# A change to a kernel

A Trainium2 kernel in Tile for eight cores. Each change is traced through the code before it is run; then its result is given, and at the end why.

## The inputs

From the reference program:

~~~python
D_MODEL = 1024
BATCH = 1
SEQ = 512
DEPTH = 2
N_META = 16
CHUNK = 64
SUB = 16
RET_HEADS = 4
RET_DK = 128
RET_DV = 128
GLA_HEADS = 4
GLA_DK = 64
GLA_DV = 128
GLA_GATE_RANK = 16
GLA_TAU = 16.0
D_FF = 2816
CONV_W = 3
ROPE_BASE = 10000.0
EPS = 1e-6
RET_QK = RET_HEADS * RET_DK
RET_V = RET_HEADS * RET_DV
GLA_QK = GLA_HEADS * GLA_DK
GLA_V = GLA_HEADS * GLA_DV
D_MIX = RET_V + GLA_V
IN_SPLITS = (RET_QK, RET_QK, RET_V, RET_V, GLA_QK, GLA_QK, GLA_V, GLA_V, GLA_GATE_RANK)
IN_WIDTH = 2 * RET_QK + 2 * RET_V + 2 * GLA_QK + 2 * GLA_V + GLA_GATE_RANK
kernel_name = "hybrid_retention_gla_convffn"
_drawn_inputs = setup_float32
def setup_float32(seed: int = 0) -> dict:
    key = jax.random.key(0)
    ks = jax.random.split(key, 18)
    nrm = lambda k, shape, s: jax.random.normal(k, shape, jnp.float32) * s
    gain = lambda k, shape: 1.0 + 0.02 * jax.random.normal(k, shape, jnp.float32)
    return {
        "x": nrm(ks[0], (BATCH, SEQ, D_MODEL), 1.0),
        "meta_tokens": nrm(ks[1], (N_META, D_MODEL), 1.0),
        "pre_mix_norm": gain(ks[2], (DEPTH, D_MODEL)),
        "w_in": nrm(ks[3], (DEPTH, D_MODEL, IN_WIDTH), D_MODEL ** -0.5),
        "gla_gate_w2": nrm(ks[4], (DEPTH, GLA_GATE_RANK, GLA_QK), GLA_GATE_RANK ** -0.5),
        "gla_gate_b": nrm(ks[5], (DEPTH, GLA_QK), 0.1),
        "ret_norm_w": gain(ks[6], (DEPTH, RET_V)),
        "gla_norm_w": gain(ks[7], (DEPTH, GLA_V)),
        "w_out": nrm(ks[8], (DEPTH, D_MIX, D_MODEL), D_MIX ** -0.5),
        "post_mix_norm": gain(ks[9], (DEPTH, D_MODEL)),
        "pre_ffn_norm": gain(ks[10], (DEPTH, D_MODEL)),
        "ffn_up": nrm(ks[11], (DEPTH, D_MODEL, 2 * D_FF), D_MODEL ** -0.5),
        "ffn_conv_w": nrm(ks[12], (DEPTH, CONV_W, 2 * D_FF), CONV_W ** -0.5),
        "ffn_conv_b": nrm(ks[13], (DEPTH, 2 * D_FF), 0.02),
        "ffn_down": nrm(ks[14], (DEPTH, D_FF, D_MODEL), D_FF ** -0.5),
        "post_ffn_norm": gain(ks[15], (DEPTH, D_MODEL)),
    }
def setup_float32(seed=0):
    import zlib
    import numpy as np
    out = dict(_drawn_inputs(seed))
    spreads = {}
    factors = {'ret_norm_w': 2.885, 'gla_norm_w': 3.08, 'post_ffn_norm': 2.822}
    for name, (base, spread) in spreads.items():
        noise = np.random.default_rng([zlib.crc32(name.encode()), seed]).standard_normal(out[name].shape)
        drawn = base * np.exp(spread * noise) if base else spread * noise
        out[name] = __import__('jax').numpy.asarray(drawn.astype(out[name].dtype))
    for name, factor in factors.items():
        out[name] = (out[name] * factor).astype(out[name].dtype)
    return out
def setup_inputs():
    return {k: jnp.asarray(v).astype(jnp.bfloat16) for k, v in setup_float32(0).items()}
~~~

## The kernel

This version passes the check below.

~~~python
import numpy as np
import ml_dtypes
from concourse import mybir
import concourse.bass as bass
BF = mybir.dt.bfloat16
F32 = mybir.dt.float32
ACT = mybir.ActivationFunctionType
ALU = mybir.AluOpType
GROUPS = [list(range(8))]
D = 1024
L = 528
DFF = 2816
FT = [128, 128, 96]
EPS = 1e-6
def input_shard_spec():
    return {}
def _tables():
    bf = ml_dtypes.bfloat16
    ident = np.eye(128, dtype=np.float32)
    perm = np.zeros((128, 128), np.float32)
    for m in range(128):
        perm[(m + 64) % 128, m] = 1.0
    mask = np.zeros((128, 64), np.float32)
    for p in range(128):
        mask[p, (p % 64):] = 1.0
    j = np.arange(64)[:, None]
    cols = []
    for t in range(64):
        cols.append((j <= t).astype(np.float32) - (j <= 16 * (t // 16) + 7))
    for a in range(4):
        for t in range(16 * (a + 1)):
            cols.append((j <= 16 * a + 7).astype(np.float32) - (j <= t))
    for t in range(64):
        cols.append((j <= 63).astype(np.float32) - (j <= t))
    for t in range(64):
        cols.append((j <= t).astype(np.float32))
    mx = np.concatenate(cols, axis=1)
    mx = np.concatenate([mx, mx], axis=0)
    jm = np.arange(128)[:, None]
    cols = [(jm <= t).astype(np.float32) - (jm <= 7) for t in range(16)]
    cols += [(jm <= 7).astype(np.float32) - (jm <= t) for t in range(16)]
    cols += [(jm <= 15).astype(np.float32) - (jm <= t) for t in range(16)]
    mm = np.concatenate(cols, axis=1)
    mm[16:] = 0.0
    sel = np.concatenate([(jm < 64).astype(np.float32), (jm >= 64).astype(np.float32)], axis=1)
    common = np.concatenate([ident, perm, mask, mx, mm, sel], axis=1).astype(bf)
    half = 64
    inv = (10000.0 ** (-np.arange(half, dtype=np.float32) / half)).astype(np.float32)
    ang = np.arange(L, dtype=np.float32)[None, :] * inv[:, None]
    c, s = np.cos(ang), np.sin(ang)
    rope = np.zeros((8, 128, 2 * L), np.float32)
    scal = np.zeros((8, 128, 4), np.float32)
    zb = np.zeros((8, 2, 128), np.float32)
    for core in range(8):
        if core < 4:
            rope[core, :64, :L] = c
            rope[core, 64:, :L] = c
            rope[core, :64, L:] = -s
            rope[core, 64:, L:] = s
            scal[core, :, 0] = 128.0 ** -0.5
            scal[core, :, 1] = 1.0
            g = 1.0 - 2.0 ** (-5.0 - core)
            g16 = g ** 16
            z0 = np.log(g16 / (1.0 - g16))
            hi = np.float32(np.float32(z0).astype(bf))
            zb[core, 0, :] = hi
            zb[core, 1, :] = z0 - hi
        else:
            rope[core, :, :L] = 1.0
            scal[core, :64, 0] = 64.0 ** -0.5
            scal[core, :, 2] = 1.0
        scal[core, :, 3] = float(core == 0)
    return common, rope.astype(bf), scal, zb.astype(bf)
def kernel(tc, ins, outs):
    nc = tc.nc
    out = outs[0]
    common, rope, scal, zb = _tables()
    t_common = nc.inline_tensor(common, name="t_common")
    t_rope = nc.inline_tensor(rope, name="t_rope")
    t_scal = nc.inline_tensor(scal, name="t_scal")
    t_zb = nc.inline_tensor(zb, name="t_zb")
    pid = nc.partition_id()
    f = pid // 4
    h = pid - f * 4
    q_off = nc.s_assert_within(pid * 128 + f * 1792 - f * pid * 64, 0, 2304, skip_runtime_bounds_check_because="pid in range(8)")
    k_off = nc.s_assert_within(pid * 128 + 512 + f * 1536 - f * pid * 64, 0, 2560, skip_runtime_bounds_check_because="pid in range(8)")
    v_off = nc.s_assert_within(pid * 128 + 1024 + f * 1024, 0, 2944, skip_runtime_bounds_check_because="pid in range(8)")
    g_off = nc.s_assert_within(pid * 128 + 1536 + f * 1024, 0, 3456, skip_runtime_bounds_check_because="pid in range(8)")
    h64 = nc.s_assert_within(h * 64, 0, 192, skip_runtime_bounds_check_because="pid in range(8)")
    h128 = nc.s_assert_within(h * 128, 0, 384, skip_runtime_bounds_check_because="pid in range(8)")
    f_off = nc.s_assert_within(pid * 352, 0, 2464, skip_runtime_bounds_check_because="pid in range(8)")
    x_off = nc.s_assert_within(pid * 66, 0, 462, skip_runtime_bounds_check_because="pid in range(8)")
    a_off = nc.s_assert_within(pid * 66 + ((8 - pid) // 8) * 16 - 16, 0, 446, skip_runtime_bounds_check_because="pid in range(8)")
    p1 = nc.s_assert_within(pid, 0, 7, skip_runtime_bounds_check_because="pid in range(8)")
    import contextlib
    with contextlib.ExitStack() as es:
        cp = es.enter_context(tc.sbuf_pool(name="const", bufs=1))
        wp = es.enter_context(tc.sbuf_pool(name="wts", bufs=2))
        rp = es.enter_context(tc.sbuf_pool(name="row", bufs=1))
        mp = es.enter_context(tc.sbuf_pool(name="mix", bufs=1))
        sp = es.enter_context(tc.sbuf_pool(name="small", bufs=1))
        ap = es.enter_context(tc.sbuf_pool(name="xch", bufs=1))
        def dep(a, b, cls):
            tc.add_manual_dep(a.ins, b.ins.name, mybir.DependencyInfo(cls, mybir.DependencyReason.DATA), reason="order")
        NOSYNC, SYNC = mybir.DependencyClass.NoSync, mybir.DependencyClass.Sync
        tab = {"cur": None, "acts": []}
        def preload(name):
            p = nc.scalar.preload_act_table_set(name)
            for a in tab["acts"]:
                dep(p, a, NOSYNC)
            tab["cur"], tab["acts"] = p, []
        def act(*a, **kw):
            r = nc.scalar.activation(*a, **kw)
            if tab["cur"] is not None:
                dep(r, tab["cur"], NOSYNC)
            tab["acts"].append(r)
            return r
        xb = cp.tile([50, D], BF, name="xb")
        nc.sync.dma_start(xb[:], ins["x"][0, bass.ds(x_off, 50), :])
        xa = cp.tile([16, D], BF, name="xa")
        nc.sync.dma_start(xa[:], ins["x"][0, bass.ds(a_off, 16), :])
        com = cp.tile([128, 722], BF, name="com")
        nc.scalar.dma_start(com[:, 0:128], t_common[:, 0:128])
        mt = cp.tile([16, D], BF, name="mt")
        nc.scalar.dma_start(mt[:], ins["meta_tokens"][:, :])
        sc = cp.tile([128, 4], F32, name="scal")
        nc.scalar.dma_start(sc[:], t_scal[bass.ds(p1, 1), :, :].rearrange("o p c -> (o p) c"))
        preload("natural_log_exp_and_others")
        ident, perm, mask = com[:, 0:128], com[:, 128:256], com[:, 256:320]
        mx, mm, sel = com[:, 320:672], com[:, 672:720], com[:, 720:722]
        vrow = cp.tile([64, 128], BF, name="vrow")
        for i, nm in enumerate(("pre_mix_norm", "post_mix_norm", "pre_ffn_norm", "post_ffn_norm")):
            nc.gpsimd.dma_start(vrow[16 * i:16 * i + 16, :], ins[nm][:, :].rearrange("l (k p) -> (l k) p", p=128))
        crow = cp.tile([52, 128], BF, name="crow")
        nc.vector.memset(crow[:], 0.0)
        w2l = cp.tile([34, 2, 128], BF, name="w2l")
        nc.vector.memset(w2l[:], 0.0)
        zbt = cp.tile([34, 128], BF, name="zbt")
        nc.vector.memset(zbt[:], 0.0)
        nc.gpsimd.dma_start(w2l[0:16, :, 0:64], ins["gla_gate_w2"][:, :, bass.ds(h64, 64)].rearrange("l r c -> r l c"))
        nc.gpsimd.dma_start(w2l[32:33, :, 0:64], ins["gla_gate_b"][:, bass.ds(h64, 64)].unsqueeze(0))
        nc.gpsimd.dma_start(zbt[32:34, :], t_zb[bass.ds(p1, 1), :, :].rearrange("o p c -> (o p) c"))
        rp_t = cp.tile([128, 2 * L], BF, name="rope")
        wtiles = [{}, {}]
        def gated(ins_, gate):
            if gate is not None:
                dep(ins_, gate, SYNC)
        def load_wi(l, gate=None, gate2=None, mid=None):
            wi = wp.tile([128, 8, 528], BF, name="wi")
            win = ins["w_in"]
            gated(nc.sync.dma_start(wi[:, :, 512:528], win[l, :, 3584:3600].rearrange("(k p) c -> p k c", p=128)), gate)
            wtiles[l]["wi"] = wi
            def part(j, off, g):
                gated(nc.sync.dma_start(wi[:, :, 128 * j:128 * j + 128],
                                        win[l, :, bass.ds(off, 128)].rearrange("(k p) c -> p k c", p=128)), g)
            part(0, q_off, gate)
            part(1, k_off, gate)
            rest = lambda g: (part(2, v_off, g), part(3, g_off, g))
            if mid is None:
                rest(gate)
            return rest
        def load_wo(l, gate=None):
            wo = wp.tile([128, 8, D], BF, name="wo")
            for j in range(4):
                gated(nc.sync.dma_start(wo[:, 2 * j:2 * j + 2, :],
                                        ins["w_out"][l, 256 * j:256 * j + 256, :].rearrange("(k p) c -> p k c", p=128)), gate)
            wtiles[l]["wo"] = wo
        def load_ffn(l, gate=None):
            up = wp.tile([128, 8, 704], BF, name="up")
            for a in range(2):
                for kh_ in range(2):
                    gated(nc.sync.dma_start(up[:, 4 * kh_:4 * kh_ + 4, 352 * a:352 * a + 352],
                                            ins["ffn_up"][l, 512 * kh_:512 * kh_ + 512, bass.ds(f_off + a * DFF, 352)]
                                            .rearrange("(k p) c -> p k c", p=128)), gate)
            dn = wp.tile([128, 3, D], BF, name="dn")
            dsrc = ins["ffn_down"]
            gated(nc.sync.dma_start(dn[:, 0:2, :], dsrc[l, bass.ds(f_off, 256), :].rearrange("(i p) c -> p i c", p=128)), gate)
            gated(nc.sync.dma_start(dn[0:96, 2, :], dsrc[l, bass.ds(f_off + 256, 96), :]), gate)
            wtiles[l]["up"], wtiles[l]["dn"] = up, dn
        wi_rest = load_wi(0, mid=True)
        def load_conv(gate):
            cw = ins["ffn_conv_w"][:, :, :].rearrange("l w (a f) -> l a w f", a=2)
            cbs = ins["ffn_conv_b"][:, :].rearrange("l (a f) -> l a f", a=2)
            for l in range(2):
                for a in range(2):
                    r = 6 * (2 * l + a)
                    gated(nc.sync.dma_start(crow[r:r + 6, :], cw[l, a, :, bass.ds(f_off, 256)].rearrange("w (i p) -> w i p", p=128)), gate)
                    r = 24 + 3 * (2 * l + a)
                    gated(nc.sync.dma_start(crow[r:r + 3, 0:96], cw[l, a, :, bass.ds(f_off + 256, 96)]), gate)
            for l in range(2):
                gated(nc.sync.dma_start(crow[36 + 4 * l:40 + 4 * l, :], cbs[l, :, bass.ds(f_off, 256)].rearrange("a (i p) -> a i p", p=128)), gate)
                gated(nc.sync.dma_start(crow[44 + 2 * l:46 + 2 * l, 0:96], cbs[l, :, bass.ds(f_off + 256, 96)]), gate)
            gated(nc.sync.dma_start(crow[48:50, :], ins["ret_norm_w"][:, bass.ds(h128, 128)]), gate)
            gated(nc.sync.dma_start(crow[50:52, :], ins["gla_norm_w"][:, bass.ds(h128, 128)]), gate)
        ones = cp.tile([128, 128], BF, name="ones")
        nc.vector.memset(ones[:], 1.0)
        zer = cp.tile([128, 320], BF, name="zer")
        nc.vector.memset(zer[:], 0.0)
        epst = cp.tile([128, 1], F32, name="epst")
        nc.vector.memset(epst[:], EPS)
        A2 = cp.tile([128, 4, 128], BF, name="A2")
        nc.vector.memset(A2[:], 0.0)
        hT = rp.tile([128, 8, 66], F32, name="hT")
        hbf = rp.tile([128, 8, 66], BF, name="hbf")
        hw = rp.tile([128, 8, 66], BF, name="hw")
        nv = cp.tile([128, 64], BF, name="nv")
        cv = cp.tile([128, 52], F32, name="cv")
        hw_ = cp.tile([128, 2], F32, name="hnw")
        fid = cp.tile([16, 32], BF, name="fid")
        nc.vector.tensor_scalar_mul(fid[:, 0:16], ident[0:16, 0:16], sc[0:16, 3:4])
        nc.vector.tensor_sub(fid[:, 16:32], ident[0:16, 0:16], fid[:, 0:16])
        with tc.psum_pool(name="ps0", bufs=1) as pp:
            xT = pp.tile([128, 8, 128], F32, name="xT")
            for k in range(8):
                ks = slice(128 * k, 128 * k + 128)
                nc.tensor.matmul(xT[:, k, 16:66], xb[:, ks], ident[0:50, 0:50], start=True, stop=True)
            for k in range(8):
                ks = slice(128 * k, 128 * k + 128)
                nc.tensor.matmul(xT[:, k, 0:16], mt[:, ks], fid[:, 0:16], start=True, stop=False)
                nc.tensor.matmul(xT[:, k, 0:16], xa[:, ks], fid[:, 16:32], start=False, stop=True)
            nc.vector.tensor_copy(hT[:], xT[:, :, 0:66])
            vT = pp.tile([128, 64], BF, name="vT")
            nc.tensor.transpose(vT[:], vrow[:], ident[0:64, 0:64])
            nc.vector.tensor_copy(nv[:], vT[:])
        def late_setup():
            with tc.psum_pool(name="ps1", bufs=1) as pp:
                cT = pp.tile([128, 52], BF, name="cT")
                nc.tensor.transpose(cT[:], crow[:], ident[0:52, 0:52])
                nc.vector.tensor_copy(cv[:], cT[:])
            hd = sp.tile([128, 2], F32, name="hd")
            nc.vector.tensor_sub(hd[:], cv[:, 48:50], cv[:, 50:52])
            nc.vector.scalar_tensor_tensor(hw_[:], hd[:], sc[:, 1:2], cv[:, 50:52], ALU.mult, ALU.add)
        def prep(l):
            w2 = cp.tile([34, 128], BF, name=f"w2_{l}")
            nc.vector.scalar_tensor_tensor(w2[:], w2l[:, l, :], sc[0:34, 2:3], zbt[:], ALU.mult, ALU.add)
            wtiles[l]["w2"] = w2
            wi = wtiles[l]["wi"]
            wz = wp.tile([128, 8, 128], BF, name="wz")
            wgs = mp.tile([16, 8, 128], BF, name="wgs")
            with tc.psum_pool(name=f"pz{l}", bufs=1) as pp:
                wg = pp.tile([16, 8, 128], BF, name="wg")
                for k in range(8):
                    nc.tensor.transpose(wg[:, k, :], wi[:, k, 512:528], ident)
                nc.vector.tensor_copy(wgs[:], wg[:])
                wzp = pp.tile([128, 8, 128], F32, name="wzp")
                for k in range(8):
                    nc.tensor.matmul(wzp[:, k, :], wgs[:, k, :], w2[0:16, :], start=True, stop=True)
                nc.vector.tensor_copy(wz[:], wzp[:])
            wtiles[l]["wz"] = wz
        def centre(l):
            wi = wtiles[l]["wi"]
            rs = sp.tile([128, 8], F32, name="rs")
            nc.vector.reduce_sum(rs[:], wi[:, :, 256:384], axis=mybir.AxisListType.X)
            rs2 = sp.tile([128, 8], F32, name="rs2")
            nc.vector.tensor_scalar(rs2[:], rs[:], sc[:, 1:2], 1.0 / 128.0, ALU.mult, ALU.mult)
            nc.vector.tensor_sub(wi[:, :, 256:384], wi[:, :, 256:384], rs2[:].unsqueeze(2).to_broadcast([128, 8, 128]))
        def conv_col(l, a, w, i):
            if w < 3:
                c = 6 * (2 * l + a) + 2 * w + i if i < 2 else 24 + 3 * (2 * l + a) + w
            else:
                c = 36 + 4 * l + 2 * a + i if i < 2 else 44 + 2 * l + a
            return cv[0:FT[i], c:c + 1]
        def bk(ap66):
            return ap66.unsqueeze(1).to_broadcast([128, 8, 66])
        def bw(col8):
            return col8.unsqueeze(2).to_broadcast([128, 8, 66])
        hss = {}
        last = {}
        def colsum(pp, tag, t):
            ms = pp.tile([128, 66], F32, name=tag)
            for k in range(8):
                last["pe"] = nc.tensor.matmul(ms[:], ones[:], t[:, k, :], start=(k == 0), stop=(k == 7))
            return ms
        def rsq(src, tag, dt_, more=()):
            ln = sp.tile([128, 66], F32, name="ln" + tag)
            act(ln[:], src, ACT.Ln, bias=epst[:], scale=1.0 / D)
            res = []
            for i, d in enumerate((dt_,) + tuple(more)):
                r = sp.tile([128, 66], d, name=f"r{tag}{i}")
                act(r[:], ln[:], ACT.Exp, scale=-0.5)
                res.append(r)
            return res
        def warm(pp, n):
            t = pp.tile([128, 512], F32, name="warm", tag="warm")
            for i in range(n):
                mmi = nc.tensor.matmul(t[:], com[:, 0:128], com[:, 0:512], start=True, stop=True)
                dep(mmi, last["pe"], NOSYNC)
                last["pe"] = mmi
        def send(hw2, r):
            hn = sp.tile([128, 8, 66], BF, name="hn")
            evs = [ap.tile([128, 4, 8, 66], BF, name=f"ev{j}") for j in range(2)]
            for j in range(2):
                last["hn"] = nc.vector.tensor_mul(hn[:, 4 * j:4 * j + 4], hw2[:, 4 * j:4 * j + 4],
                                                  r[:].unsqueeze(1).to_broadcast([128, 4, 66]))
            with tc.collective(replica_groups=GROUPS, shared_outs=[e[:] for e in evs], sems=2) as cc:
                incs = []
                for j in range(2):
                    incs.append(cc.remote_dma_broadcast_einops(
                        evs[j][:], hn[:, 4 * j:4 * j + 4], remote_sem=cc.sems[j], repeat="R p k f -> S p k R f"))
                for j in range(2):
                    cc.wait_inc(cc.sems[j], incs[j], acquire=[evs[j][:]])
            return evs
        def residual(pp, y, w1, w2):
            sq = sp.tile([128, 8, 66], BF, name="sq")
            nc.scalar.activation(sq[:], y, ACT.Square)
            yw = sp.tile([128, 8, 66], BF, name="yw")
            nc.vector.tensor_mul(yw[:], y, bw(w1))
            m1 = colsum(pp, "ms1", sq)
            if w2 is None:
                (r1,) = rsq(m1[:], "a", F32)
                t = sp.tile([128, 8, 66], F32, name="yt")
                for j in range(2):
                    k4 = slice(4 * j, 4 * j + 4)
                    nc.vector.tensor_mul(t[:, k4], yw[:, k4], r1[:].unsqueeze(1).to_broadcast([128, 4, 66]))
                    nc.vector.tensor_add(hbf[:, k4], hT[:, k4], t[:, k4])
                return None
            r1, r1b = rsq(m1[:], "a", F32, (BF,))
            yq = sp.tile([128, 8, 66], BF, name="yq")
            nc.gpsimd.tensor_mul(yq[:], yw[:], yw[:])
            hy = sp.tile([128, 8, 66], BF, name="hy")
            nc.vector.tensor_mul(hy[:], hbf[:], yw[:])
            m2 = colsum(pp, "ms2", hy)
            yww = sp.tile([128, 8, 66], BF, name="yww")
            nc.vector.tensor_mul(yww[:], yw[:], bw(w2))
            m3 = colsum(pp, "ms3", yq)
            a1 = sp.tile([128, 66], F32, name="a1")
            nc.vector.scalar_tensor_tensor(a1[:], m2[:], 2.0, r1[:], ALU.mult, ALU.mult)
            c1 = sp.tile([128, 66], F32, name="cc1")
            nc.vector.tensor_add(c1[:], a1[:], hss["t"][:])
            t2 = sp.tile([128, 8, 66], BF, name="t2r")
            nc.vector.tensor_mul(t2[:], yww[:], bk(r1b[:]))
            hw2 = sp.tile([128, 8, 66], BF, name="hw2")
            b0 = sp.tile([128, 66], F32, name="b0")
            nc.vector.tensor_mul(b0[:], m3[:], r1[:])
            b1 = sp.tile([128, 66], F32, name="b1")
            nc.vector.tensor_mul(b1[:], b0[:], r1[:])
            s = sp.tile([128, 66], F32, name="hss", tag="hssB" if hss.get("i") else "hssA")
            hss["i"] = not hss.get("i")
            nc.vector.tensor_add(s[:], b1[:], c1[:])
            nc.vector.tensor_add(hw2[:], hw[:], t2[:])
            hss["t"] = s
            (r2,) = rsq(s[:], "b", BF)
            warm(pp, 12)
            evs = send(hw2, r2)
            t = sp.tile([128, 8, 66], F32, name="yt")
            nc.vector.tensor_mul(t[:], yw[:], bk(r1[:]))
            nc.vector.tensor_add(hT[:], hT[:], t[:])
            return evs
        def next_w(w):
            nc.gpsimd.tensor_copy(hbf[:], hT[:])
            nc.gpsimd.tensor_mul(hw[:], hT[:], bw(w))
        def first_norm(pp):
            w = nv[:, 0:8]
            sq = sp.tile([128, 8, 66], BF, name="sq")
            nc.scalar.activation(sq[:], hT[:], ACT.Square)
            nc.vector.tensor_mul(hw[:], hT[:], bw(w))
            m = colsum(pp, "ms1", sq)
            s = sp.tile([128, 66], F32, name="hss", tag="hssB")
            nc.vector.tensor_copy(s[:], m[:])
            hss["t"] = s
            (r,) = rsq(m[:], "b", BF)
            return send(hw, r)
        def evk(evs, k):
            return evs[k // 4][:, k % 4].rearrange("p r f -> p (r f)")
        H = ((0, 272), (272, 528))
        def mixer(l, evs):
            W = wtiles[l]
            wi, w2, wo, wz = W["wi"], W["w2"], W["wo"], W["wz"]
            mrg = mp.tile([128, 8, 66], BF, name="mrg")
            mrf = mrg[:].rearrange("p a b -> p (a b)")
            with tc.psum_pool(name=f"pm{l}", bufs=8) as pp:
                def bank(name, shape, dt_=F32):
                    return pp.tile(shape, dt_, name=name, tag="b")
                def tk(c0, n):
                    return slice(16 + 64 * c0, 16 + 64 * (c0 + n))
                def pj(ts, col, k0, k1):
                    for t, (a, b) in zip(ts, H):
                        for k in range(k0, k1):
                            nc.tensor.matmul(t[:, 0:b - a], wi[:, k, col:col + 128], evk(evs, k)[:, a:b], start=(k == 0), stop=(k == 7))
                def two(name):
                    return [bank(f"{name}{i}", [128, 512]) for i in range(2)]
                zps = [bank("zA", [128, 3, 128]), bank("zB", [128, 2, 128])]
                slots = [(0, 0), (0, 1), (0, 2), (1, 0), (1, 1)]
                def zmm(k0, k1):
                    for s_, (t, i) in enumerate(slots):
                        a = 16 + 128 * (s_ - 1) if s_ else 0
                        for k in range(k0, k1):
                            nc.tensor.matmul(zps[t][:, i, :], evk(evs, k)[:, a:a + 128], wz[:, k, :], start=(k == 0), stop=False)
                        if k1 == 8:
                            nc.tensor.matmul(zps[t][:, i, :], ones[32:34, :], w2[32:34, :], start=False, stop=True)
                q = two("q")
                for s_, (t, i) in enumerate(slots):
                    a = 16 + 128 * (s_ - 1) if s_ else 0
                    for k in range(8):
                        nc.tensor.matmul(zps[t][:, i, :], evk(evs, k)[:, a:a + 128], wz[:, k, :], start=(k == 0), stop=False)
                    nc.tensor.matmul(zps[t][:, i, :], ones[32:34, :], w2[32:34, :], start=False, stop=True)
                az = mp.tile([128, 5, 128], F32, name="az")
                tz = mp.tile([128, 5, 128], F32, name="tz")
                la = mp.tile([128, 5, 128], F32, name="la")
                lhi = mp.tile([128, 5, 128], BF, name="lhi")
                llo = mp.tile([128, 5, 128], BF, name="llo")
                for zp, ss in zip(zps, (slice(0, 3), slice(3, 5))):
                    nc.scalar.activation(az[:, ss], zp[:], ACT.Abs)
                    nc.vector.tensor_scalar(tz[:, ss], zp[:], 0.0, -144.0, ALU.min, ALU.max)
                    act(az[:, ss], az[:, ss], ACT.Exp, scale=-1.0)
                    act(az[:, ss], az[:, ss], ACT.Ln, bias=1.0)
                    nc.vector.tensor_sub(lhi[:, ss], tz[:, ss], az[:, ss])
                    nc.vector.tensor_sub(la[:, ss], tz[:, ss], az[:, ss])
                    nc.vector.tensor_sub(llo[:, ss], la[:, ss], lhi[:, ss])
                pj(q, 0, 0, 8)
                kk = two("k")
                pj(kk, 128, 0, 8)
                qb = mp.tile([128, L], BF, name="qb")
                kb = mp.tile([128, L], BF, name="kb")
                for t, (a, b) in zip(q, H):
                    nc.scalar.copy(qb[:, a:b], t[:, 0:b - a])
                for t, (a, b) in zip(kk, H):
                    nc.vector.tensor_scalar_mul(kb[:, a:b], t[:, 0:b - a], sc[:, 0:1])
                ee = mp.tile([128, 8, 352], BF, name="ee")
                em = mp.tile([128, 48], BF, name="em")
                dec = mp.tile([128, 8], F32, name="dec")
                def decay(c):
                    i, rows = 1 + c // 2, slice(64 * (c % 2), 64 * (c % 2) + 64)
                    X = bank("X", [128, 352])
                    nc.tensor.matmul(X[:], lhi[rows, i, :], mx[rows, :], start=True, stop=False)
                    nc.tensor.matmul(X[:], llo[rows, i, :], mx[rows, :], start=False, stop=True)
                    act(ee[:, c, :], X[:], ACT.Exp, scale=1.0 / 16)
                qr = mp.tile([128, L], BF, name="rrq")
                kr = mp.tile([128, L], BF, name="rrk")
                def rope_(src, dst, half, tag):
                    a, b = H[half]
                    t1 = mp.tile([128, 272], BF, name="t1" + tag)
                    nc.gpsimd.tensor_mul(t1[:, 0:b - a], src[:, a:b], rp_t[:, a:b])
                    rps = bank("rps", [128, 512])
                    nc.tensor.matmul(rps[:, 0:b - a], perm, src[:, a:b], start=True, stop=True)
                    t2 = mp.tile([128, 272], BF, name="t2" + tag)
                    nc.vector.tensor_mul(t2[:, 0:b - a], rps[:, 0:b - a], rp_t[:, L + a:L + b])
                    nc.vector.tensor_add(dst[:, a:b], t1[:, 0:b - a], t2[:, 0:b - a])
                qh = mp.tile([128, 8, 64], BF, name="qh")
                kh = mp.tile([128, 8, 160], BF, name="kh")
                kt = mp.tile([128, L], BF, name="kt")
                qt = mp.tile([128, 8, 64], BF, name="qt")
                qm = mp.tile([128, 16], BF, name="qm")
                km = mp.tile([128, 16], BF, name="km")
                offs = [0, 16, 48, 96]
                def x4(ap, hf):
                    return ap[:, tk(4 * hf, 4)].rearrange("p (c j) -> p c j", j=64)
                def apply(hf):
                    cs = slice(4 * hf, 4 * hf + 4)
                    nc.gpsimd.tensor_mul(x4(kt, hf), x4(kr, hf), ee[:, cs, 224:288])
                    if hf == 0:
                        nc.vector.tensor_mul(kt[:, 0:16], kr[:, 0:16], em[:, 32:48])
                    for a in range(4):
                        w = 16 * (a + 1)
                        nc.vector.tensor_mul(kh[:, cs, offs[a]:offs[a] + w], x4(kr, hf)[:, :, 0:w],
                                             ee[:, cs, 64 + offs[a]:64 + offs[a] + w])
                    nc.vector.tensor_mul(qh[:, cs], x4(qr, hf), ee[:, cs, 0:64])
                    if hf == 0:
                        nc.vector.tensor_mul(km[:], kr[:, 0:16], em[:, 16:32])
                        nc.vector.tensor_mul(qm[:], qr[:, 0:16], em[:, 0:16])
                    nc.vector.tensor_mul(qt[:, cs], x4(qr, hf), ee[:, cs, 288:352])
                for hf in range(2):
                    rope_(kb, kr, hf, f"k{hf}")
                    rope_(qb, qr, hf, f"q{hf}")
                    if hf == 0:
                        Xm = bank("Xm", [128, 64])
                        nc.tensor.matmul(Xm[:, 0:48], lhi[0:16, 0, :], mm[0:16, :], start=True, stop=False)
                        nc.tensor.matmul(Xm[:, 0:48], llo[0:16, 0, :], mm[0:16, :], start=False, stop=True)
                        act(em[:], Xm[:, 0:48], ACT.Exp, scale=1.0 / 16)
                    for c in range(4 * hf, 4 * hf + 4):
                        decay(c)
                    apply(hf)
                Xd = bank("Xd", [128, 8])
                for i in range(4):
                    nc.tensor.matmul(Xd[:, 2 * i:2 * i + 2], lhi[:, 1 + i, :], sel, start=True, stop=False)
                    nc.tensor.matmul(Xd[:, 2 * i:2 * i + 2], llo[:, 1 + i, :], sel, start=False, stop=True)
                act(dec[:], Xd[:], ACT.Exp, scale=1.0 / 16)
                v = bank("v", [128, 4, 128])
                for i in range(4):
                    for k in range(8):
                        nc.tensor.matmul(v[:, i, :], evk(evs, k)[:, tk(2 * i, 2)], wi[:, k, 256:384], start=(k == 0), stop=(k == 7))
                vb = mp.tile([128, 4, 128], BF, name="vb")
                nc.scalar.copy(vb[:], v[:])
                vm = bank("vm", [128, 128])
                for k in range(8):
                    nc.tensor.matmul(vm[0:16, :], evk(evs, k)[:, 0:16], wi[:, k, 256:384], start=(k == 0), stop=(k == 7))
                vmb = mp.tile([16, 128], BF, name="vmb")
                nc.scalar.copy(vmb[:], vm[0:16, :])
                ktm = bank("ktm", [128, 128], BF)
                nc.tensor.transpose(ktm[0:16, :], kt[:, 0:16], ident)
                ktmb = mp.tile([16, 128], BF, name="ktmb")
                nc.scalar.copy(ktmb[:], ktm[0:16, :])
                ktb = mp.tile([128, 4, 128], BF, name="ktb")
                kvm = bank("kvm", [128, 128])
                nc.tensor.matmul(kvm[:], ktmb[:], vmb[:], start=True, stop=True)
                S = sp.tile([128, 128], F32, name="S", tag="S0")
                nc.vector.tensor_copy(S[:], kvm[:])
                sts = []
                kvs = [bank("kv", [128, 4, 128]) for _ in range(2)]
                for hf in range(2):
                    ktp = bank("ktp", [128, 2, 128], BF)
                    for ii in range(2):
                        nc.tensor.transpose(ktp[:, ii, :], kt[:, tk(4 * hf + 2 * ii, 2)], ident)
                    nc.scalar.copy(ktb[:, 2 * hf:2 * hf + 2, :], ktp[:])
                    for cc_ in range(4):
                        c = 4 * hf + cc_
                        if c < 7:
                            i, rows = c // 2, slice(64 * (c % 2), 64 * (c % 2) + 64)
                            nc.tensor.matmul(kvs[c % 2][:, c // 2, :], ktb[rows, i, :], vb[rows, i, :], start=True, stop=True)
                    for cc_ in range(4):
                        c = 4 * hf + cc_
                        Sb = mp.tile([128, 128], BF, name=f"Sb{c}")
                        nc.scalar.copy(Sb[:], S[:])
                        sts.append(Sb)
                        if c < 7:
                            S2 = sp.tile([128, 128], F32, name="S", tag=f"S{(c + 1) % 2}")
                            nc.vector.scalar_tensor_tensor(S2[:], S[:], dec[:, c:c + 1], kvs[c % 2][:, c // 2, :], ALU.mult, ALU.add)
                            S = S2
                for hf in range(2):
                    at = bank("at", [128, 3, 64])
                    nw = 192 if hf == 0 else 128
                    nc.tensor.matmul(at[:].rearrange("p a b -> p (a b)")[:, 0:nw], zer[:, 0:128], zer[:, 0:nw], start=True, stop=True)
                    for ii in range(2):
                        for a in range(4):
                            for qd in range(2):
                                for j in range(2):
                                    c = 4 * hf + 2 * ii + j
                                    n = 16 * a + 8 * (qd + 1)
                                    t0 = 16 * a + 8 * qd
                                    nc.tensor.matmul(at[64 * j:64 * j + n, ii, t0:t0 + 8], kh[:, c, offs[a]:offs[a] + n],
                                                     qh[:, c, t0:t0 + 8], start=True, stop=True)
                    if hf == 0:
                        for qd in range(2):
                            n = 8 * (qd + 1)
                            nc.tensor.matmul(at[0:n, 2, 8 * qd:8 * qd + 8], km[:, 0:n], qm[:, 8 * qd:8 * qd + 8], start=True, stop=True)
                        am = mp.tile([16, 16], BF, name="am")
                        nc.vector.tensor_mul(am[:], at[0:16, 2, 0:16], mask[0:16, 0:16])
                    for j in range(2):
                        ps_ = slice(64 * j, 64 * j + 64)
                        nc.vector.tensor_mul(A2[ps_, 2 * hf:2 * hf + 2, 64 * j:64 * j + 64], at[ps_, 0:2, :],
                                             mask[ps_, :].unsqueeze(1).to_broadcast([64, 2, 64]))
                g = two("g")
                pj(g, 384, 0, 8)
                gsw = mp.tile([128, L], BF, name="gsw")
                gc = mp.tile([128, L], BF, name="gc")
                ge = mp.tile([128, L], F32, name="ge")
                gs = mp.tile([128, L], BF, name="gs")
                for t, (a, b) in zip(g, H):
                    nc.vector.tensor_scalar_max(gc[:, a:b], t[:, 0:b - a], -80.0)
                act(ge[:], gc[:], ACT.Exp, scale=-1.0)
                act(ge[:], ge[:], ACT.Ln, bias=1.0)
                act(gs[:], ge[:], ACT.Exp, scale=-1.0)
                nc.gpsimd.tensor_mul(gsw[:], gc[:], gs[:])
                for hf, (lo_, hi_) in enumerate(H):
                    n = hi_ - lo_
                    o = bank("o", [128, 512])
                    base = 16 if hf == 0 else 0
                    if hf == 0:
                        nc.tensor.matmul(o[:, 0:16], vmb[:], am[:], start=True, stop=True)
                    for ii in range(2):
                        i = 2 * hf + ii
                        p0 = base + 128 * ii
                        nc.tensor.matmul(o[:, p0:p0 + 128], vb[:, i, :], A2[:, i, :], start=True, stop=False)
                        for j in range(2):
                            c = 2 * i + j
                            nc.tensor.matmul(o[:, p0 + 64 * j:p0 + 64 * j + 64], sts[c][:], qt[:, c, :], start=False, stop=(j == 1))
                    sq = mp.tile([128, 272], BF, name=f"osq{hf}")
                    nc.scalar.activation(sq[:, 0:n], o[:, 0:n], ACT.Square)
                    ms = bank("oms", [128, 512])
                    last["pe"] = nc.tensor.matmul(ms[:, 0:n], ones[:], sq[:, 0:n], start=True, stop=True)
                    ln = mp.tile([128, 272], F32, name=f"oln{hf}")
                    act(ln[:, 0:n], ms[:, 0:n], ACT.Ln, bias=epst[:], scale=1.0 / 128)
                    r = mp.tile([128, 272], BF, name=f"orr{hf}")
                    act(r[:, 0:n], ln[:, 0:n], ACT.Exp, scale=-0.5)
                    gr = mp.tile([128, 272], BF, name=f"gr{hf}")
                    nc.vector.tensor_mul(gr[:, 0:n], r[:, 0:n], gsw[:, lo_:hi_])
                    nc.vector.scalar_tensor_tensor(mrf[:, lo_:hi_], o[:, 0:n], hw_[:, l:l + 1], gr[:, 0:n], ALU.mult, ALU.mult)
            mr = ap.tile([128, 8, 66], BF, name="mr")
            with tc.psum_pool(name=f"po{l}", bufs=1) as pp:
                warm(pp, 10)
                with tc.collective(replica_groups=GROUPS, shared_outs=[mr[:]], sems=1) as cc:
                    inc = cc.remote_dma_broadcast_einops(mr[:], mrg[:], remote_sem=cc.sems[0], rearrange="R p S f -> S p R f")
                    cc.wait_inc(cc.sems[0], inc, acquire=[mr[:]])
                y = pp.tile([128, 8, 128], F32, name="y")
                for m in range(8):
                    for k in range(8):
                        nc.tensor.matmul(y[:, m, 0:66], wo[:, k, 128 * m:128 * m + 128], mr[:, k, :], start=(k == 0), stop=(k == 7))
                evs = residual(pp, y[:, :, 0:66], nv[:, 16 + 8 * l:24 + 8 * l], nv[:, 32 + 8 * l:40 + 8 * l])
            if l == 0:
                next_w(nv[:, 8:16])
            return evs
        def ffn(l, evs):
            up, dn = wtiles[l]["up"], wtiles[l]["dn"]
            preload("gelu_apprx_tanh_and_others")
            acts = []
            part = mp.tile([128, 8, 8, 66], BF, name="part", tag="ee")
            with tc.psum_pool(name=f"pf{l}", bufs=4) as pp:
                for i in range(3):
                    m = FT[i]
                    cs = []
                    for a in range(2):
                        u = pp.tile([128, 2, 512], F32, name="u", tag="pj")
                        col = 352 * a + 128 * i
                        for hh in range(2):
                            for k in range(8):
                                nc.tensor.matmul(u[0:m, hh, 0:264], up[:, k, col:col + m], evk(evs, k)[:, 264 * hh:264 * hh + 264],
                                                 start=(k == 0), stop=(k == 7))
                        ub = mp.tile([128, 2 + L], BF, name="ub", tag=("qb", "kb", "gc")[(2 * i + a) % 3])
                        nc.gpsimd.memset(ub[0:m, 0:2], 0.0)
                        nc.scalar.copy(ub[0:m, 2:].rearrange("p (a b) -> p a b", a=2), u[0:m, :, 0:264])
                        c0 = mp.tile([128, L], F32, name="c0", tag=("az", "tz", "la")[(2 * i + a) % 3])
                        nc.scalar.activation(c0[0:m], ub[0:m, 2:], ACT.Identity, bias=conv_col(l, a, 3, i), scale=conv_col(l, a, 2, i))
                        nc.vector.scalar_tensor_tensor(c0[0:m], ub[0:m, 1:1 + L], conv_col(l, a, 1, i), c0[0:m], ALU.mult, ALU.add)
                        c1 = mp.tile([128, L], BF if a else F32, name="c1", tag=("ge", "c1x", "gs", "gsw")[2 * a + i % 2])
                        nc.vector.scalar_tensor_tensor(c1[0:m], ub[0:m, 0:L], conv_col(l, a, 0, i), c0[0:m], ALU.mult, ALU.add)
                        cs.append(c1)
                    ge = mp.tile([128, L], BF, name="gel", tag=("rrq", "rrk")[i % 2])
                    act(ge[0:m], cs[0][0:m], ACT.Gelu_apprx_tanh)
                    at_ = mp.tile([128, 8, 66], BF, name=f"act{i}")
                    nc.vector.tensor_mul(at_[0:m].rearrange("p a b -> p (a b)"), ge[0:m], cs[1][0:m])
                    acts.append(at_)
                preload("natural_log_exp_and_others")
                rcv = [ap.tile([128, 8, 2, 66], BF, name=f"rc{j}") for j in range(4)]
                yps = {}
                def down(m, parts):
                    if m not in yps:
                        yps[m] = pp.tile([128, 2, 512], F32, name="yp", tag="pj")
                    for hh in range(2):
                        for i in parts:
                            nc.tensor.matmul(yps[m][:, hh, 0:264], dn[0:FT[i], i, 128 * m:128 * m + 128],
                                             acts[i][0:FT[i], 4 * hh:4 * hh + 4, :], start=(i == 0), stop=(i == 2))
                with tc.collective(replica_groups=GROUPS, shared_outs=[t[:] for t in rcv], sems=4) as cc:
                    incs = []
                    for m in range(4):
                        down(m, (0, 1))
                    for m in range(8):
                        down(m, (2,) if m < 4 else (0, 1, 2))
                        pv = part[:, m].rearrange("p s f -> p (s f)").rearrange("p (a b) -> p a b", a=2)
                        if m % 2:
                            nc.vector.tensor_copy(pv, yps[m][:, :, 0:264])
                            incs.append(cc.remote_dma_broadcast_einops(
                                rcv[m // 2][:], part[:, m - 1:m + 1], remote_sem=cc.sems[m // 2],
                                rearrange="R p m S f -> S p R m f"))
                        else:
                            nc.scalar.copy(pv, yps[m][:, :, 0:264])
                    for j in range(4):
                        cc.wait_inc(cc.sems[j], incs[j], acquire=[rcv[j][:]])
            with tc.psum_pool(name=f"pd{l}", bufs=1) as pp:
                y = pp.tile([128, 8, 128], F32, name="yd")
                for j in range(4):
                    for r in range(8):
                        nc.tensor.matmul(y[:, 2 * j:2 * j + 2, 0:66], ident, rcv[j][:, r], start=(r == 0), stop=(r == 7))
                evs = residual(pp, y[:, :, 0:66], nv[:, 48 + 8 * l:56 + 8 * l], None if l else nv[:, 8:16])
                if l == 0:
                    return evs
                fins = [wp.tile([66, 8, 512], BF, name=f"fin{j}", tag=("wo", "up")[j]) for j in range(2)]
                with tc.collective(replica_groups=GROUPS, shared_outs=[t[:] for t in fins], sems=2) as cc:
                    incs = []
                    for j in range(2):
                        fo = pp.tile([66, 4, 128], BF, name=f"fo{j}")
                        for k in range(4):
                            nc.tensor.transpose(fo[:, k, :], hbf[:, 4 * j + k, :], ident)
                        fs = mp.tile([66, 512], BF, name=f"fs{j}")
                        nc.scalar.copy(fs[:], fo[:].rearrange("p a b -> p (a b)"))
                        incs.append(cc.remote_dma_broadcast_einops(fins[j][:], fs[:], remote_sem=cc.sems[j], repeat="R p f -> S p R f"))
                    for j in range(2):
                        cc.wait_inc(cc.sems[j], incs[j], acquire=[fins[j][:]])
                for j in range(2):
                    cols = slice(512 * j, 512 * j + 512)
                    nc.sync.dma_start(out[0, 50:512, cols].rearrange("(r p) f -> p r f", p=66), fins[j][:, 1:8, :])
                    nc.scalar.dma_start(out[0, 0:50, cols], fins[j][16:66, 0, :])
        with tc.psum_pool(name="psn", bufs=1) as pp:
            evs = first_norm(pp)
        wi_rest(last["hn"])
        nc.sync.dma_start(com[:, 128:722], t_common[:, 128:722])
        nc.sync.dma_start(rp_t[:], t_rope[bass.ds(p1, 1), :, :].rearrange("o p c -> (o p) c"))
        prep(0)
        centre(0)
        next_w(nv[:, 32:40])
        gm = cp.tile([1, 4], BF, name="gm")
        g0 = nc.vector.tensor_copy(gm[:, 0:1], evs[1][0:1, 0, 0, 0:1])
        load_wo(0, g0)
        load_conv(g0)
        load_ffn(0, g0)
        load_wi(1, g0)
        late_setup()
        evs = mixer(0, evs)
        g1 = nc.vector.tensor_copy(gm[:, 1:2], evs[1][0:1, 0, 0, 0:1])
        load_wo(1, g1)
        prep(1)
        centre(1)
        evs = ffn(0, evs)
        next_w(nv[:, 40:48])
        g2 = nc.vector.tensor_copy(gm[:, 2:3], evs[1][0:1, 0, 0, 0:1])
        load_ffn(1, g2)
        evs = mixer(1, evs)
        ffn(1, evs)
~~~

## The check

Each version is built for the chip and then run in the instruction-level simulator with its race detector on. The run must end, and the outputs must be finite and agree with the reference within bounds. A version can fail by a data race, a semaphore race, a deadlock, NaN or inf, wrong values, a read of memory that it has not written, or a refusal by the build. The simulator fills memory that was never written with NaN and refuses most reads of bytes that still belong to an earlier tile. Tile gives a tile its slot at its first write; tiles of one tag take their slots in the order in which the code first writes them, while other ready work may be reordered; a deadlock over slots is found when the kernel is built. The race detector takes semaphore waits and drains, with what follows from them, as order. Queue order serves between TensorE's matmuls and transposes, except in the row-tile case below; on another engine it does not order a compute instruction's write after an earlier compute instruction's read, whatever the distance. It also counts as data races, when nothing orders them, two engines on one PSUM bank and 32-partition quadrant, reads included; two matmuls from different row tiles of one tiling mode into one bank and quadrant; and two Pool instructions in which different Q7 cores both read or both write the same 16 partitions, the cores being counted from each operand's start partition. A wait on an engine's compute instruction covers its earlier compute instructions. Most reads of SBUF or PSUM bytes last written under another tensor's name are refused, padding included.

## Change 1, to the kernel above

~~~diff
--- before.py
+++ after.py
@@ -121,16 +121,16 @@
         nc.sync.dma_start(xa[:], ins["x"][0, bass.ds(a_off, 16), :])
         com = cp.tile([128, 722], BF, name="com")
         nc.scalar.dma_start(com[:, 0:128], t_common[:, 0:128])
+        vrow = cp.tile([64, 128], BF, name="vrow")
         mt = cp.tile([16, D], BF, name="mt")
         nc.scalar.dma_start(mt[:], ins["meta_tokens"][:, :])
         sc = cp.tile([128, 4], F32, name="scal")
         nc.scalar.dma_start(sc[:], t_scal[bass.ds(p1, 1), :, :].rearrange("o p c -> (o p) c"))
-        preload("natural_log_exp_and_others")
         ident, perm, mask = com[:, 0:128], com[:, 128:256], com[:, 256:320]
         mx, mm, sel = com[:, 320:672], com[:, 672:720], com[:, 720:722]
-        vrow = cp.tile([64, 128], BF, name="vrow")
         for i, nm in enumerate(("pre_mix_norm", "post_mix_norm", "pre_ffn_norm", "post_ffn_norm")):
-            nc.gpsimd.dma_start(vrow[16 * i:16 * i + 16, :], ins[nm][:, :].rearrange("l (k p) -> (l k) p", p=128))
+            (nc.gpsimd if i else nc.scalar).dma_start(vrow[16 * i:16 * i + 16, :], ins[nm][:, :].rearrange("l (k p) -> (l k) p", p=128))
+        preload("natural_log_exp_and_others")
         crow = cp.tile([52, 128], BF, name="crow")
         nc.vector.memset(crow[:], 0.0)
         w2l = cp.tile([34, 2, 128], BF, name="w2l")
@@ -142,6 +142,7 @@
         nc.gpsimd.dma_start(zbt[32:34, :], t_zb[bass.ds(p1, 1), :, :].rearrange("o p c -> (o p) c"))
         rp_t = cp.tile([128, 2 * L], BF, name="rope")
         wtiles = [{}, {}]
+        last = {}
         def gated(ins_, gate):
             if gate is not None:
                 dep(ins_, gate, SYNC)
@@ -220,16 +221,23 @@
                 nc.tensor.matmul(xT[:, k, 0:16], xa[:, ks], fid[:, 16:32], start=False, stop=True)
             nc.vector.tensor_copy(hT[:], xT[:, :, 0:66])
             vT = pp.tile([128, 64], BF, name="vT")
-            nc.tensor.transpose(vT[:], vrow[:], ident[0:64, 0:64])
-            nc.vector.tensor_copy(nv[:], vT[:])
-        def late_setup():
-            with tc.psum_pool(name="ps1", bufs=1) as pp:
-                cT = pp.tile([128, 52], BF, name="cT")
-                nc.tensor.transpose(cT[:], crow[:], ident[0:52, 0:52])
-                nc.vector.tensor_copy(cv[:], cT[:])
+            nc.tensor.transpose(vT[:, 0:16], vrow[0:16, :], ident[0:16, 0:16])
+            nc.vector.tensor_copy(nv[:, 0:16], vT[:, 0:16])
+        def late_norms():
+            with tc.psum_pool(name="ps2", bufs=1) as pp:
+                vT = pp.tile([128, 64], BF, name="vT2")
+                nc.tensor.transpose(vT[:], vrow[:], ident[0:64, 0:64])
+                nc.vector.tensor_copy(nv[:, 16:64], vT[:, 16:64])
+        def late_setup(cT):
+            nc.tensor.transpose(cT, crow[:], ident[0:52, 0:52])
+            nc.vector.tensor_copy(cv[:], cT)
             hd = sp.tile([128, 2], F32, name="hd")
             nc.vector.tensor_sub(hd[:], cv[:, 48:50], cv[:, 50:52])
             nc.vector.scalar_tensor_tensor(hw_[:], hd[:], sc[:, 1:2], cv[:, 50:52], ALU.mult, ALU.add)
+        def after(ins_, key):
+            if key in last:
+                dep(ins_, last[key], NOSYNC)
+            return ins_
         def prep(l):
             w2 = cp.tile([34, 128], BF, name=f"w2_{l}")
             nc.vector.scalar_tensor_tensor(w2[:], w2l[:, l, :], sc[0:34, 2:3], zbt[:], ALU.mult, ALU.add)
@@ -240,20 +248,23 @@
             with tc.psum_pool(name=f"pz{l}", bufs=1) as pp:
                 wg = pp.tile([16, 8, 128], BF, name="wg")
                 for k in range(8):
-                    nc.tensor.transpose(wg[:, k, :], wi[:, k, 512:528], ident)
-                nc.vector.tensor_copy(wgs[:], wg[:])
+                    last["pe"] = after(nc.tensor.transpose(wg[:, k, :], wi[:, k, 512:528], ident), "pe")
+                after(nc.vector.tensor_copy(wgs[:], wg[:]), "dve")
                 wzp = pp.tile([128, 8, 128], F32, name="wzp")
                 for k in range(8):
-                    nc.tensor.matmul(wzp[:, k, :], wgs[:, k, :], w2[0:16, :], start=True, stop=True)
-                nc.vector.tensor_copy(wz[:], wzp[:])
+                    last["pe"] = after(nc.tensor.matmul(wzp[:, k, :], wgs[:, k, :], w2[0:16, :], start=True, stop=True), "pe")
+                for k in range(0, 8, 4):
+                    after(nc.vector.tensor_copy(wz[:, k:k + 4], wzp[:, k:k + 4]), "dve")
             wtiles[l]["wz"] = wz
         def centre(l):
             wi = wtiles[l]["wi"]
-            rs = sp.tile([128, 8], F32, name="rs")
-            nc.vector.reduce_sum(rs[:], wi[:, :, 256:384], axis=mybir.AxisListType.X)
-            rs2 = sp.tile([128, 8], F32, name="rs2")
-            nc.vector.tensor_scalar(rs2[:], rs[:], sc[:, 1:2], 1.0 / 128.0, ALU.mult, ALU.mult)
-            nc.vector.tensor_sub(wi[:, :, 256:384], wi[:, :, 256:384], rs2[:].unsqueeze(2).to_broadcast([128, 8, 128]))
+            for k in range(0, 8, 2):
+                wv = wi[:, k:k + 2, 256:384]
+                rs = sp.tile([128, 2], F32, name=f"rs{k}")
+                after(nc.vector.reduce_sum(rs[:], wv, axis=mybir.AxisListType.X), "dve")
+                rs2 = sp.tile([128, 2], F32, name=f"rt{k}")
+                after(nc.vector.tensor_scalar(rs2[:], rs[:], sc[:, 1:2], 1.0 / 128.0, ALU.mult, ALU.mult), "dve")
+                (nc.gpsimd if l == 0 else nc.vector).tensor_sub(wv, wv, rs2[:].unsqueeze(2).to_broadcast([128, 2, 128]))
         def conv_col(l, a, w, i):
             if w < 3:
                 c = 6 * (2 * l + a) + 2 * w + i if i < 2 else 24 + 3 * (2 * l + a) + w
@@ -265,7 +276,6 @@
         def bw(col8):
             return col8.unsqueeze(2).to_broadcast([128, 8, 66])
         hss = {}
-        last = {}
         def colsum(pp, tag, t):
             ms = pp.tile([128, 66], F32, name=tag)
             for k in range(8):
@@ -359,6 +369,7 @@
             nc.vector.tensor_copy(s[:], m[:])
             hss["t"] = s
             (r,) = rsq(m[:], "b", BF)
+            warm(pp, 14)
             return send(hw, r)
         def evk(evs, k):
             return evs[k // 4][:, k % 4].rearrange("p r f -> p (r f)")
@@ -539,6 +550,8 @@
                         ps_ = slice(64 * j, 64 * j + 64)
                         nc.vector.tensor_mul(A2[ps_, 2 * hf:2 * hf + 2, 64 * j:64 * j + 64], at[ps_, 0:2, :],
                                              mask[ps_, :].unsqueeze(1).to_broadcast([64, 2, 64]))
+                if l == 0:
+                    late_setup(bank("cT", [128, 52], BF)[:])
                 g = two("g")
                 pj(g, 384, 0, 8)
                 gsw = mp.tile([128, L], BF, name="gsw")
@@ -574,7 +587,7 @@
                     act(r[:, 0:n], ln[:, 0:n], ACT.Exp, scale=-0.5)
                     gr = mp.tile([128, 272], BF, name=f"gr{hf}")
                     nc.vector.tensor_mul(gr[:, 0:n], r[:, 0:n], gsw[:, lo_:hi_])
-                    nc.vector.scalar_tensor_tensor(mrf[:, lo_:hi_], o[:, 0:n], hw_[:, l:l + 1], gr[:, 0:n], ALU.mult, ALU.mult)
+                    last["dve"] = nc.vector.scalar_tensor_tensor(mrf[:, lo_:hi_], o[:, 0:n], hw_[:, l:l + 1], gr[:, 0:n], ALU.mult, ALU.mult)
             mr = ap.tile([128, 8, 66], BF, name="mr")
             with tc.psum_pool(name=f"po{l}", bufs=1) as pp:
                 warm(pp, 10)
@@ -675,23 +688,23 @@
         nc.sync.dma_start(com[:, 128:722], t_common[:, 128:722])
         nc.sync.dma_start(rp_t[:], t_rope[bass.ds(p1, 1), :, :].rearrange("o p c -> (o p) c"))
         prep(0)
+        late_norms()
         centre(0)
         next_w(nv[:, 32:40])
         gm = cp.tile([1, 4], BF, name="gm")
-        g0 = nc.vector.tensor_copy(gm[:, 0:1], evs[1][0:1, 0, 0, 0:1])
+        g0 = nc.gpsimd.tensor_copy(gm[:, 0:1], evs[1][0:1, 0, 0, 0:1])
+        load_conv(g0)
         load_wo(0, g0)
-        load_conv(g0)
         load_ffn(0, g0)
         load_wi(1, g0)
-        late_setup()
         evs = mixer(0, evs)
-        g1 = nc.vector.tensor_copy(gm[:, 1:2], evs[1][0:1, 0, 0, 0:1])
-        load_wo(1, g1)
         prep(1)
         centre(1)
+        g1 = nc.gpsimd.tensor_copy(gm[:, 1:2], evs[1][0:1, 0, 0, 0:1])
+        load_wo(1, g1)
         evs = ffn(0, evs)
         next_w(nv[:, 40:48])
-        g2 = nc.vector.tensor_copy(gm[:, 2:3], evs[1][0:1, 0, 0, 0:1])
+        g2 = nc.gpsimd.tensor_copy(gm[:, 2:3], evs[1][0:1, 0, 0, 0:1])
         load_ffn(1, g2)
         evs = mixer(1, evs)
         ffn(1, evs)
~~~

### Trace

1. Hunks in order.
   - `vrow` is created earlier. Its rows 0:16 now come from the `nc.scalar` queue, the others stay on `nc.gpsimd`, and `preload` follows.
   - `last = {}` moves up, and its later copy is dropped.
   - The setup transposes only `vrow[0:16, :]` into `nv[:, 0:16]`. `late_norms` fills `nv[:, 16:64]` from PSUM pool `ps2`. `late_setup` takes a PSUM view `cT`. `after` adds NoSync edges.
   - `prep` gets those edges, and the `wz` copy is split in two halves of four k.
   - `centre` works on pairs of k, with the subtract on Pool for l == 0.
   - `first_norm` gains `warm(pp, 14)`: PSUM tag `warm` in pool `psn`, operands from `com`.
   - `mixer` calls `late_setup` on a tag-`b` bank when l == 0 and records `last["dve"]`.
   - The main sequence calls `late_norms`, puts `g0`, `g1`, `g2` on Pool, moves `load_conv` ahead of `load_wo`, and moves `g1` with `load_wo(1, g1)` behind `prep(1)` and `centre(1)`.

2. `vrow` and `nv`. Does any reader of `nv` come before its columns are written? `first_norm` reads `nv[:, 0:8]`. The setup writes `nv[:, 0:16]` from a transpose of `vrow[0:16, :]`, the 16 rows of `pre_mix_norm` (8 per layer, 2 layers). `ident[0:16, 0:16]` lies in `com[:, 0:128]`, which was loaded. Columns 16:64 are first read by `next_w(nv[:, 32:40])`, which stands after `late_norms()`. By then all four DMAs into `vrow` are traced, so the 64-row transpose has writers for every row. This closes.

3. `cT` in the mixer. Its shape is [128, 52] BF under tag `b`, 104 bytes, and the slot is 2 KiB because `q` is [128, 512] F32. The transpose is BF in and BF out, with an even count of 52. Its reader is `nc.vector.tensor_copy(cv[:], cT)`, a legal PSUM read.
   - Readers of `cv`: `hw_` is first read in the o loop, after the call. `conv_col` is used in `ffn`, also after it.
   - Writers of `crow`: the memset and `load_conv(g0)`, both before `mixer(0, evs)`.
   - Could the slot cycle? The eight-slot ring is taken in code order. `cT` needs an older tile freed; the older ones at this place are `at` banks, `kvs`, `ktp` and the like, each with its readers already printed above. `cT` itself is freed by a copy that waits for nothing later. `crow` waits for `g0`, which waits for `evs[1]`, already received. No cycle follows.

4. `prep` with edges. For l = 0, `last["pe"]` is whatever `first_norm` left, and "dve" is not in `last`, so `after` skips that edge. For l = 1, the edges point from older instructions (the residual's `warm` and the mixer's last `scalar_tensor_tensor`) to newer ones. Every edge runs forward in code order, and the earlier `wgs`, whose slot `prep(1)` reuses, is last read in `prep(0)`, so no cycle arises. The split of `wz` reads `wzp[:, 0:4]` (2 KiB, bank one) and `wzp[:, 4:8]` (bank two), and all eight k are covered.

5. `centre`. The trips k = 0, 2, 4, 6 take `wi[:, k:k + 2, 256:384]`. The sums are [128, 2] under distinct names `rs0`, `rt0` to `rs6`, `rt6`, so none waits for a slot. For l = 0 the subtract runs on Pool with all operands in SBUF, in place over one element order; the Pool engine has no PSUM operand here. The v columns are loaded by `wi_rest(last["hn"])`, traced earlier. This closes.

6. `gm` on Pool. `evs[1][0:1, 0, 0, 0:1]` is SBUF, acquired by `cc.wait_inc`, and `gm` columns 0, 1, 2 are distinct. `g1` now follows `prep(1)` and `centre(1)`, which use `wi` and not `wo`. `load_wo(1)` stands before `mixer(1, evs)`, its only user. Legal, and no reader is stranded.

7. `warm(pp, 14)` in `first_norm`. In pool `psn`, `ms1` and `warm` take one bank each, so there is room. `last["pe"]` exists because `colsum` set it. The remaining question is its operands: `nc.tensor.matmul(t[:], com[:, 0:128], com[:, 0:512], start=True, stop=True)`. Who has written `com[:, 128:512]` by then?
   - The first write is `nc.scalar.dma_start(com[:, 0:128], t_common[:, 0:128])`, 128 columns.
   - The other is `nc.sync.dma_start(com[:, 128:722], t_common[:, 128:722])`. It stands in the main sequence after the block `with tc.psum_pool(name="psn", bufs=1) as pp: evs = first_norm(pp)` and after `wi_rest(last["hn"])`.
   - `com` has no memset.

8. Could the scheduler place that DMA ahead of the matmuls? Tile follows the traced order of accesses to a tile: the matmul reads the columns first and the DMA writes them later, so the DMA is made to wait for the read. All 14 trips, first, middle and last alike, thus read columns 128 to 511 (384 of 512, on all 128 partitions) before any writer. `com` is a tile of the first pool, with `bufs=1`, so nothing of the kernel filled those bytes earlier. They hold the simulator's NaN fill.

9. Is the result harmless because `t` is never read? The earlier calls of `warm`, in `mixer` and `residual`, come after the full `com` load, so their operands were written. Here the discarded product does not remove the read itself. The check counts a read of memory that the version has not written as a failure. The product would also put NaN into the `warm` bank, which no later line reads into an output.

10. Weighing. Steps 2 to 6 leave no race, cycle or illegal operand. Step 7 gives a fault certain on every schedule, in the first phase of the run. The expected failure is the read of never-written columns of `com` by the first new warm-up matmul, with a NaN report on that same instruction as the nearest alternative name.

Verdict before the run: it reads memory that it has not written, or goes out of bounds (chance of passing: 4 in 100).

### Result

The version read memory that it had not written, or went out of bounds.

~~~text
concourse.bass_interp.WorkerFailure: Worker process crashed during simulation: 1 (exit code 1), 2 (exit code 1), 3 (exit code 1), 4 (exit code 1), 5 (exit code 1), 6 (exit code 1), 7 (exit code 1), 8 (exit code 1)
Worker 1 raised RuntimeError: Attempt to read data for sbuf tensor com_123 (id: 8) accessed memory that's partially uninitialized
(The other workers' errors are in this exception's `raised`, and on stderr.)
~~~

## Trying a fix

Steps 7 and 8 of the trace found this fault: the message's partly uninitialized `com_123` is `com`, whose columns 128:512 the 14 new warm-up matmuls read before their load. The repair needs a written 512-column operand; `sq`, already read by `colsum`, gives it without moving the load.

~~~diff
--- before.py
+++ after.py
@@ -291,8 +291,9 @@
                 res.append(r)
             return res
-        def warm(pp, n):
+        def warm(pp, n, rhs=None):
+            rhs = com[:, 0:512] if rhs is None else rhs
             t = pp.tile([128, 512], F32, name="warm", tag="warm")
             for i in range(n):
-                mmi = nc.tensor.matmul(t[:], com[:, 0:128], com[:, 0:512], start=True, stop=True)
+                mmi = nc.tensor.matmul(t[:], com[:, 0:128], rhs, start=True, stop=True)
                 dep(mmi, last["pe"], NOSYNC)
                 last["pe"] = mmi
@@ -370,5 +371,5 @@
             hss["t"] = s
             (r,) = rsq(m[:], "b", BF)
-            warm(pp, 14)
+            warm(pp, 14, sq[:].rearrange("p a b -> p (a b)")[:, 0:512])
             return send(hw, r)
         def evk(evs, k):
~~~

`sq` holds 8 x 66 = 528 written BF columns per partition, so all 512 moving columns are initialized, and `com[:, 0:128]` is loaded. No tile is added; the next write of `sq`, in `residual`, merely waits for 14 more reads. The other `warm` calls keep `com`, complete by then. The risk is a second fault hidden behind the early stop, in the Pool `centre` or the `cT` bank, though both appear ordered. Chance of passing: 88 in 100.

The patched version passed the check.

The run confirms that all operands are written and that no fault was hidden behind the first in `centre` or the `cT` bank; the patched version was not run on a chip. The patch cures the fault and keeps the 14 warm-ups at 512 columns. It gives up only the shared operand: `sq` stays in use through these matmuls. The other `warm` calls follow the full `com` load and need no mending.

## Why change 1 failed

The deciding rule is the check's own: a matmul that reads memory that the version has not yet written is refused, even where its result is dropped.

The kernel before the change had the same line in `warm`, but its calls sit in `residual` and after the mixer's pool, both traced after the second `com` load.

By the code, only the checker objects. No line reads the `warm` tile, and stale SBUF bytes would reach no output; no run on a chip is shown here.

The trace in hindsight. The forecast was right. Steps 7 and 8 decided it.

Step 5 is false where it says "so none waits for a slot". `centre` is called twice, and `sp` has `bufs=1`, so the four `rs` and four `rt` tiles of `centre(1)` must take slots that the tiles of `centre(0)` used. The readers in the first call come earlier in the code and wait for nothing in the second, so this makes no cycle, and the patched version passed with it.

The result settles the doubt of steps 9 and 10: a discarded product does not excuse the read, and the report is of uninitialized memory, not NaN.

To carry over. When a helper with fixed operands, such as a warm-up matmul, gains an earlier call, check that every operand column it reads has a writer before that call, even if its result is thrown away.
